# Two-block YOCO trunk: gated linear attention, differential attention, and two FFNs

A Trainium2 kernel in Tile, and a series of changes to it. Each change is traced through the code, then its result is given.

The kernel carries 256 tokens of width 2048 through two mixer and FFN blocks. Weights arrive by `nc.sync.dma_start` in five "raw" tiles; ScalarE (VectorE for the first) casts each to a float32r `hi`, VectorE (GpSimd for some) subtracts to get `lo`, and rings of nine `hi` and `lo` tiles feed TensorE, which forms hi·hi, hi·lo and lo·hi. On the fast slices a pair of column chunks takes seven products, kinds "a" to "d", from sums of weights and from prepared forms of the activations. These products gather in six `acc` PSUM tiles and one `tp` tile (`duo_apart` takes a second `tp` tile for plain products), and `early` and `late` combine the banks. Tile orders all accesses by data dependencies and slots, while `defer`/`tick` set the order of the code and `issue_after` adds issue-order edges.

## The inputs

The reference program's inputs, by name, type and shape:

~~~text
x: float32 [1, 256, 2048]
rel_bias_table: float32 [32, 8]
kv_norm_g: float32 [2048]
w_kv: float32 [2048, 4096]
gla_w_in: float32 [1, 2048, 6160]
gla_w_fgate: float32 [1, 16, 1024]
gla_b_fgate: float32 [1, 1024]
gla_norm_g: float32 [1, 512]
gla_w_out: float32 [1, 2048, 2048]
diff_w_q: float32 [1, 2048, 2048]
diff_lam_q1: float32 [1, 128]
diff_lam_k1: float32 [1, 128]
diff_lam_q2: float32 [1, 128]
diff_lam_k2: float32 [1, 128]
diff_subln_g: float32 [1, 256]
diff_w_out: float32 [1, 2048, 2048]
pre_mix_g: float32 [2, 2048]
post_mix_g: float32 [2, 2048]
pre_ffn_g: float32 [2, 2048]
post_ffn_g: float32 [2, 2048]
ffn_w_gate_up: float32 [2, 2048, 11264]
ffn_w_down: float32 [2, 5632, 2048]
~~~

## The kernel

This version passes the check below. Parts that the changes do not touch are left out, as marked.

~~~python
import math
from contextlib import ExitStack, contextmanager
import numpy as np
import concourse.bass as bass
import concourse.tile as tile
from concourse import mybir
from concourse._compat import with_exitstack
from concourse.masks import make_identity
F32 = mybir.dt.float32
F32R = mybir.dt.float32r
U8 = mybir.dt.uint8
AF = mybir.ActivationFunctionType
ALU = mybir.AluOpType
AX = mybir.AxisListType
P = 128
D = 2048
SEQ = 256
KT = D // P
C = 512
D_FF = 5632
GLA_HEADS = 4
GLA_DK = 1024
GATE_RANK = 16
RANKS = 3 * GATE_RANK
GATE_TAU = 16.0
CHUNK = 64
DIFF_HEADS = 8
DIFF_HD = 128
REL_BUCKETS = 32
REL_MAX_EXACT = 16
REL_MAX_DIST = 128
EPS = 1e-6
NEG = -1.0e30
LAMBDA_INIT = 0.8 - 0.6 * math.exp(-0.3 * 1)
FF_GROUPS = ((0, 1), (2, 3), (4, 5), (6, 7), (8,), (9, 10))
FAST_MIX = (0, 2, 4, 6)
FAST_FFN = (0, 2, 3, 4, 5, 6)
FAST_SECOND = (0, 2, 4, 6)
FAST_OUT = (0, 2, 3, 5)
FAST_V = (0, 2, 4, 5)
SKEW, LAST_SKEW = 7, 8
CHAIN = (3, 4, 5, 6)
FIRST_X = {1: [(1, 0), (0, 1)], 3: [(1, 1)], 5: [(0, 2)], 7: [(1, 2)], 9: [(0, 3)], 11: [(1, 3)]}
NRAW, NRING = 5, 9
EARLY_BEHIND, LATE_BEHIND, DOWN_BEHIND, GATE_BEHIND = 3, 3, 0, 0
NEW_SUMS = ('w_g',)
V_BEGIN, V_EVERY, V_Q = 16, 3, 1
def ffn_pairs(c):
    return FAST_SECOND if c == 1 else FAST_FFN
def ffn_steps():
    steps, waiting = [], []
    for grp in FF_GROUPS:
        for n, c in enumerate(grp):
            steps.append(("up", c))
            if waiting and (n or len(grp) > 1):
                steps.append(waiting.pop(0))
        if len(grp) == 1:
            steps.append(waiting.pop(0))
            waiting.append(("down", grp, (0, 1, 2, 3)))
        else:
            steps.append(("down", grp, (0, 1)))
            waiting.append(("down", grp, (2, 3)))
    return steps + waiting
def down_order(grp, chunks):
    if len(grp) == 2 and chunks == (0, 1):
        return [(c, half + s) for half in (0, 2) for c in chunks for s in range(2)]
    return [(c, s) for c in chunks for s in range(2 * len(grp))]
def weight_stream():
    out = []
    def chunk(name, n, ns=8, s0=0):
        out.extend((name, (n, s0 + s), "plain") for s in range(ns))
    def block(name, n):
        out.extend((name, (n, s), "plain") for s in range(2))
    def duo(c1, c2, fast):
        for s in range(8):
            if s in fast:
                out.extend(("duo", (c1, c2, s), kind) for kind in ("a", "b", "c", "d"))
            else:
                out.extend((name, (n, s), "plain") for name, n in (c1, c2))
    def ffn(i):
        for kind, which, *chunks in ffn_steps():
            if kind == "down":
                out.extend((f"w_d{i}", (c, 2 * which[0] + s), "plain") for c, s in down_order(which, *chunks))
            elif which == 0:
                chunk(f"w_gu{i}", 0)
                chunk(f"w_gu{i}", 11)
            else:
                duo((f"w_gu{i}", which), (f"w_gu{i}", 11 + which), ffn_pairs(which))
    chunk("gla_w_r", 0)
    out.append(("gla_w_lr", (0, 0), "beside"))
    for h in range(GLA_HEADS):
        for name in ("gla_w_k", "gla_w_q"):
# ... lines 93 to 95 left out
    for h in range(1, GLA_HEADS):
        duo(("gla_w_v", h), ("gla_w_r", h), FAST_MIX)
    def middle_duo(name, fast):
        chunk(name, 0)
        duo((name, 1), (name, 2), fast)
        chunk(name, 3)
# ... lines 102 to 111 left out
    return out
def load_list(stream):
    out = []
    for name, idx, kind in stream:
        if kind in ("plain", "beside"):
            out.append((name, idx))
        elif kind == "a":
            out.extend((name, (n, idx[2])) for name, n in idx[:2])
    return out
class Split:
    def __init__(self, tiles):
        self.tiles = tiles
    def part(self, kt, n, sl, which):
        tile, k = self.tiles[kt // 8], kt % 8
        return tile[:, k : k + n, which, sl]
    def hi(self, kt, sl=slice(None)):
        return self.part(kt, 1, sl, 0)[:, 0, :]
    def lo(self, kt, sl=slice(None)):
        return self.part(kt, 1, sl, 1)[:, 0, :]
    def tokens(self, kt, b):
        sl = slice(b * P, (b + 1) * P)
        return self.hi(kt, sl), self.lo(kt, sl)
    def both(self, kt):
        return self.tiles[kt // 8][:, kt % 8, :, :].rearrange("p w t -> p (w t)")
class Forms:
    def __init__(self, pairs, always, tile):
        self.pairs, self.tiles, self.d = pairs, [tile], None
        self.plain = [k for k in range(KT) if k // 2 not in always]
    def all(self, i, p):
        return self.tiles[i // 4][:, i % 4, p, :, :]
    def fast(self, i, which):
        return tuple(self.all(i, p)[:, which, :] for p in range(2))
    def diff(self, kt):
        return tuple(self.d[:, self.plain.index(kt), p, :] for p in range(2))
class Trunk:
    def __init__(self, ctx, tc, t):
        self.ctx, self.tc, self.nc, self.t = ctx, tc, tc.nc, t
        def pool(name, **kw):
            return ctx.enter_context(tc.tile_pool(name=name, bufs=1, **kw))
# ... lines 151 to 156 left out
        self.n = 0
        self.later = []
        self.stream = weight_stream()
        self.loads = load_list(self.stream)
        self.n_used = self.n_done = 0
        self.subs = {}
        self.split_off = None
        self.parts = {}
        self.raws = {}
        self.n_dma = self.n_conv = self.n_take = self.n_free = 0
        self.pool_lo = set()
        self.n_narrow = 0
        self.cap = 2
        self.ident = self.const.tile([P, P], F32, tag="ident", name="ident")
    def uid(self, s):
        self.n += 1
        return f"{s}_{self.n}"
    def acc(self):
        return self.psum.tile([P, C], F32, tag="acc", name=self.uid("acc"), bufs=6)
    def tp(self):
        return self.psum.tile([P, 4, P], F32, tag="tp", name=self.uid("tp"), bufs=2)
    def scratch(self):
        return self.hs.tile([P, C], F32, tag="hs", name=self.uid("hs"), bufs=3)
    def stat(self, w=4):
        return self.const.tile([P, w], F32, tag=f"stat{w}", name=self.uid("st"), bufs=8)
    def keep(self, name, w=1):
        return self.const.tile([P, w], F32, tag=name, name=name)
    def whole(self, i, shape, name, dt=F32):
        return self.big.tile(shape, dt, tag=f"big{i}", name=name)
    def pair(self, i, what):
        return Split([self.whole(2 * i + j, [P, KT // 2, 2, SEQ], f"{what}_{j}", F32R) for j in range(2)])
    def urgent(self, fn):
        def run(*a):
            with self.tc.high_priority():
                fn(*a)
        return run
    def defer(self, ticks, fn):
        self.later.append([ticks, fn])
    def tick(self):
        for e in self.later:
            e[0] -= 1
        due = [e for e in self.later if e[0] <= 0]
        self.later = [e for e in self.later if e[0] > 0]
        for e in due:
            e[1]()
    def load(self):
        name, idx = self.loads[self.n_dma]
        raw = self.ring.tile([P, 1024], F32, tag="raw", name=self.uid("raw"), bufs=NRAW)
        self.nc.sync.dma_start(raw, self.t[name][idx])
        self.raws[self.n_dma] = raw
        self.n_dma += 1
    def raw(self):
        if self.n_dma == self.n_used:
            self.load()
        self.n_used += 1
        return self.raws.pop(self.n_used - 1)
    def places(self, w):
        if w == 1024:
            return [self.ring.tile([P, w], F32R, tag=n, name=self.uid(n), bufs=NRING) for n in ("hi", "lo")]
# ... lines 216 to 220 left out
        return [pool.tile([P, w], F32R, tag=n + "5", name=self.uid(n), bufs=bufs) for n in ("hi", "lo")]
    def split_halves(self, src):
        nc = self.nc
        hi, lo = self.places(2 * C)
        for j in range(2):
            sl = slice(j * C, (j + 1) * C)
            nc.vector.tensor_copy(hi[:, sl], src[:, sl])
            nc.vector.tensor_tensor(out=lo[:, sl], in0=src[:, sl], in1=hi[:, sl].bitcast(F32), op=ALU.subtract)
        return hi, lo
    def split(self, src, gp=False):
        nc = self.nc
        w = src.shape[-1]
        hi, lo = self.places(w)
        cast = nc.scalar.copy(hi, src)
        eng = nc.gpsimd if gp else nc.vector
        with self.past(self.split_off):
            rest = eng.tensor_tensor(out=lo, in0=src, in1=hi.bitcast(F32), op=ALU.subtract)
        if not gp:
            self.parts[self.n_conv] = cast.ins, rest.ins
        return hi, lo
    def split_beside(self, src):
        hi = self.places(1024)[0]
        self.nc.scalar.copy(hi, src)
        h, v = (a[:, : KT * RANKS].rearrange("p (k r) -> p k r", k=KT) for a in (hi, src))
        self.nc.vector.tensor_tensor(
            out=h[:, :, 2 * GATE_RANK :], in0=v[:, :, 2 * GATE_RANK :], in1=h[:, :, :GATE_RANK].bitcast(F32),
            op=ALU.subtract,
        )
        return hi
    def sums(self):
        nc = self.nc
        r1, r2 = self.pending
        t2 = self.narrow[0].tile([P, C], F32, tag="sum", name=self.uid("sum"))
        def add(out, in0, in1):
            nc.vector.tensor_tensor(out=out, in0=in0, in1=in1, op=ALU.add)
        add(r1[:, :C], r1[:, :C], r2[:, :C])
        add(r2[:, :C], r2[:, :C], r2[:, C:])
        add(t2, r1[:, :C], r2[:, C:])
        add(r1[:, C:], t2, r1[:, C:])
        self.pending = r1, r2, t2
    def add(self, out, in0, in1):
        return self.nc.vector.tensor_tensor(out=out, in0=in0, in1=in1, op=ALU.add)
    def convert_ffn(self, kind):
        if kind == "a":
            self.pending = self.raw(), self.raw()
            return self.split(self.pending[0])
        if kind == "b":
            r1, r2 = self.pending
            t1 = self.narrow[0].tile([P, C], F32, tag="sum", name=self.uid("sum"))
            self.pending = r1, r2, t1
            with self.tc.issue_after(self.parts[self.n_conv - 1][1]):
                self.add(t1, r1[:, :C], r2[:, :C])
            self.add(r2[:, :C], r2[:, :C], r2[:, C:])
            self.add(r1[:, :C], t1, r2[:, C:])
            self.add(r1[:, C:], r1[:, :C], r1[:, C:])
            return self.split(r2)
        r1, r2, t1 = self.pending
        return self.split(r1 if kind == "c" else t1)
    def convert(self):
        n = self.n_conv
        kind = self.stream[n][2]
        self.n_done += kind in ("plain", "beside", "c", "b")
        if kind == "plain":
            self.subs[n] = self.split(self.raw(), n in self.pool_lo) if n else self.split_halves(self.raw())
        elif kind == "beside":
            self.subs[n] = self.split_beside(self.raw())
        elif self.stream[n][1][0][0][:3] in NEW_SUMS:
            self.subs[n] = self.convert_ffn(kind)
        elif kind == "a":
            self.pending = self.raw(), self.raw()
            self.subs[n] = self.split(self.pending[0])
        else:
            if kind == "b":
                self.sums()
            self.subs[n] = self.split(self.pending["cbd".index(kind)])
        self.n_conv += 1
    def pump(self):
        n = len(self.stream)
        while self.n_conv < min(n, self.n_free + NRING, self.n_take + self.cap):
            self.convert()
            while self.n_dma < min(len(self.loads), self.n_done + NRAW):
                self.load()
    def take(self, name, idx, kind="plain"):
        n = self.n_take
        assert self.stream[n] == (name, idx, kind), (self.stream[n], name, idx, kind)
        self.n_take += 1
        self.pump()
        return self.subs.pop(n)
    @contextmanager
    def behind(self, ahead):
        made = [n for n in self.parts if n < self.n_take + ahead]
        if not made or not ahead:
            yield
            return
        cast, rest = self.parts[max(made)]
        with self.tc.issue_after(cast), self.tc.issue_after(rest):
            yield
    def free(self):
        self.n_free += 1
        self.cap += self.n_free >= 8
        self.pump()
    def mm_act(self, ps, aT, b, s, wp, ns, onto=False):
        nc = self.nc
        whi, wlo = wp
        for j in range(2):
            kt = 2 * s + j
            ah = aT.hi(kt, slice(b * P, (b + 1) * P))
            al = aT.lo(kt, slice(b * P, (b + 1) * P))
            rh = whi[:, j * C : (j + 1) * C]
            rl = wlo[:, j * C : (j + 1) * C]
            nc.tensor.matmul(ps, ah, rh, start=(kt == 0 and not onto), stop=False, skip_group_check=onto)
            nc.tensor.matmul(ps, ah, rl, start=False, stop=False, skip_group_check=onto)
            nc.tensor.matmul(ps, al, rh, start=False, stop=(kt == 2 * ns - 1), skip_group_check=onto)
    def chunk_act(self, aT, w, n, ns, evac, s0=0, head=0, tail=0, hook=None):
        ps = [self.acc(), self.acc()]
        subs = {}
# ... lines 337 to 361 left out
        for s in range(ns - tail, ns):
            subs[s] = self.take(w, (n, s0 + s))
            self.mm_act(ps[0], aT, 0, s, subs[s], ns)
            self.tick()
        evac(0, ps[0])
        for s in range(ns - tail, ns):
            self.mm_act(ps[1], aT, 1, s, subs[s], ns)
            self.free()
            self.tick()
        evac(1, ps[1])
    def down_act(self, aT, w, s0, order, ns, evac, skew=0, base=None):
        ps, taken = {}, {}
        def run(u, b):
            c, s = order[u]
            if c not in ps:
                ps[c] = [self.acc(), self.acc()]
                if base:
                    for i in range(2):
                        self.nc.scalar.copy(ps[c][i], base(c, i))
            if not b:
                taken[u] = self.take(w, (c, s0 + s))
            self.mm_act(ps[c][b], aT, b, s, taken[u], ns, base is not None)
            if s == ns - 1:
                evac(c, b, ps[c][b])
            if b:
                self.free()
            self.tick()
        n = len(order) - skew
        for u in range(n):
            run(u, 0)
            run(u, 1)
        for b in range(2):
            for u in range(n, len(order)):
                run(u, b)
    def triple(self, ps, a, w, j, first, last):
        nc = self.nc
        ah, al = a
        wh, wl = (t[:, j * C : (j + 1) * C] for t in w)
        nc.tensor.matmul(ps, ah, wh, start=first, stop=False)
        nc.tensor.matmul(ps, ah, wl, start=False, stop=False)
        nc.tensor.matmul(ps, al, wh, start=False, stop=last)
    def duo_act(self, aT, forms, fast, c1, c2, early, late):
        ps = [self.acc() for _ in range(6)] + [self.tp().rearrange("p j t -> p (j t)")]
        for s in range(8):
            k1, k2 = 2 * s, 2 * s + 1
            if s in fast:
                f = forms.pairs.index(s)
                plan = {
                    "a": ((0, (k1, 0)), (1, (k2, 0))),
                    "b": ((6, (f, 2)), (2, (f, 3))),
                    "c": ((4, (f, 0)), (3, (k2, 1))),
                    "d": ((5, (f, 1)),),
                }
                first, last = s == fast[0], s == fast[-1]
                for kind, prods in plan.items():
                    wp = self.take("duo", (c1, c2, s), kind)
                    for j, (bank, (i, which)) in enumerate(prods):
                        plain = kind == "a" or bank == 3
                        a = aT.tokens(i, which) if plain else forms.fast(i, which)
                        stop = last and bank in (0, 5, 6)
                        self.triple(ps[bank], a, wp, j, first, stop)
                    self.free()
                    if kind != "d":
                        self.tick()
                if last:
                    with self.behind(EARLY_BEHIND):
                        early(ps)
                continue
            for (w, n), pair in ((c1, ((1, 0), (3, 1))), (c2, ((4, 1), (2, 2)))):
                wp = self.take(w, (n, s))
                for bank, which in pair:
                    for j in range(2):
                        a = forms.diff(k1 + j) if which == 2 else aT.tokens(k1 + j, which)
                        self.triple(ps[bank], a, wp, j, False, s == 7 and j == 1)
                    if s == 7:
                        with self.behind(LATE_BEHIND):
                            late(bank, ps)
                    if bank in (2, 3):
                        self.free()
                    self.tick()
    def duo_apart(self, aT, forms, fast, chunks, early, late):
        ps = {}
        def add(bank, a, wp, j, last):
            first = bank not in ps
            if first:
                ps[bank] = self.acc() if bank < 6 else self.tp().rearrange("p j t -> p (j t)")
            self.triple(ps[bank], a, wp, j, first, last)
        for s in range(8):
            k1, k2 = 2 * s, 2 * s + 1
            if s not in fast:
                for (w, n), banks in zip(chunks, ((1, 3), (2, 7))):
                    wp = self.take(w, (n, s))
                    for b, bank in enumerate(banks):
                        for j in range(2):
                            add(bank, aT.tokens(k1 + j, b), wp, j, s == 7 and j == 1)
                        if b:
                            self.free()
                        if s == 7:
                            with self.behind(LATE_BEHIND):
                                late(bank, ps)
                        self.tick()
                continue
            f, last = forms.pairs.index(s), s == fast[-1]
            new = chunks[0][0][:3] in NEW_SUMS
            plan = {
                "a": ((0, aT.tokens(k1, 0)), (1, aT.tokens(k2, 0))),
                "b": ((6, forms.fast(f, 2)), (2, forms.fast(f, 3))),
                "c": ((5 if new else 4, forms.fast(f, 1 if new else 0)), (3, aT.tokens(k2, 1))),
                "d": ((4 if new else 5, forms.fast(f, 0 if new else 1)),),
            }
            for kind, prods in plan.items():
                wp = self.take("duo", (*chunks, s), kind)
                for j, (bank, a) in enumerate(prods):
                    add(bank, a, wp, j, last and bank in (0, 4, 5, 6))
                self.free()
                if kind != "d":
                    self.tick()
            if last:
                with self.behind(EARLY_BEHIND):
                    early(ps)
    def rest_of(self, forms, i, name):
        rest = self.whole(i, [P, KT, 2, P], name, F32R)
        m = 4 * max(len(forms.pairs) - 4, 0)
        if m:
            forms.tiles.append(rest[:, :m, :, :].rearrange("p (f w) h t -> p f h w t", w=4))
        n = m + len(forms.plain)
        forms.d = rest[:, m:n, :, :]
        rooms = self.narrow[2]
        room = rest[:, n : n + 4 * rooms, :, :].rearrange("p (r w) h t -> p r (w h t)", w=2)
        self.room = [(room[:, 2 * i, :], room[:, 2 * i + 1, :]) for i in range(rooms)]
    def build_forms(self, aT, forms, rooms):
        nc = self.nc
        def op(out, in0, in1, how):
            nc.vector.tensor_tensor(out=out, in0=in0, in1=in1, op=how)
        def split(dst, src):
            hi, lo = dst
            nc.scalar.copy(hi, src)
            op(lo, src, hi.bitcast(F32), ALU.subtract)
# ... lines 500 to 539 left out
    def summed(self, out, p=P):
        def evac(ps):
            half = self.scratch()[:p, :SEQ]
            self.nc.scalar.copy(half, ps[:p, SEQ:])
            self.nc.vector.tensor_tensor(out=out, in0=ps[:p, :SEQ], in1=half, op=ALU.add)
        return evac
# ... lines 546 to 569 left out
    def square(self, src, acc):
        junk = self.hs.tile([P, C], F32, tag="junk", name=self.uid("junk"), bufs=1)
        self.nc.scalar.activation(junk[:, : src.shape[-1]], src, AF.Square, accum_out=acc)
    def gain(self, vec, c):
        g = self.hs.tile([P, C], F32, tag="gain", name=self.uid("gain"), bufs=2)
        self.nc.sync.dma_start(g, vec[:, c * C : (c + 1) * C].partition_broadcast(P))
        return g
    @contextmanager
    def past(self, ins):
        if ins is None:
            yield
            return
        with self.tc.issue_after(ins):
            yield
    def scaled_T(self, dst, b, c, xc, gi, plain=None):
        nc = self.nc
        tp = self.tp()
        for j in range(4):
            nc.tensor.transpose(tp[:, j, :], xc[:, j * P : (j + 1) * P], self.ident)
        hi, lo = (dst.part(4 * c, 4, slice(b * P, (b + 1) * P), i) for i in range(2))
        g = [self.gcols[:, gi * KT + 4 * c + j : gi * KT + 4 * c + j + 1] for j in range(4)]
        for j in range(4):
            nc.scalar.activation(hi[:, j, :], tp[:, j, :], AF.Copy, scale=g[j])
        for j in range(4):
            last = nc.vector.scalar_tensor_tensor(
                out=lo[:, j, :], in0=tp[:, j, :], scalar=g[j], in1=hi[:, j, :].bitcast(F32),
                op0=ALU.mult, op1=ALU.subtract,
            )
        if plain is not None and b == 0:
            self.split_off = last.ins
        if plain is not None:
            nc.scalar.copy(plain[:, 4 * c : 4 * c + 4, b * P : (b + 1) * P], tp)
    def scaled(self, dst, kt, xt, gi):
        nc = self.nc
# ... lines 604 to 609 left out
    def x_square(self, ss, b, c):
        self.square(self.x[:, b, c * C : (c + 1) * C], ss[:, c : c + 1])
    def row_rstd(self, rs, name):
# ... lines 613 to 618 left out
        r = self.const.tile([P, SEQ], F32, tag="row_rstd", name=name)
        nc.scalar.copy(r, ps[:, :2, :].rearrange("p b t -> p (b t)"))
        return r
    def add_norm(self, fgs, b, ss):
        nc = self.nc
        rs = self.rstd(ss, D, 4)
        def pieces():
            for c, fg in enumerate(fgs):
                xc = self.x[:, b, c * C : (c + 1) * C]
                nc.vector.scalar_tensor_tensor(out=xc, in0=fg, scalar=rs, in1=xc, op0=ALU.mult, op1=ALU.add)
                yield xc
        return pieces()
    def keep_busy(self, n, rhs):
        ps = self.acc()
        for i in range(n):
            self.nc.tensor.matmul(ps[:, :P], self.ones, rhs, start=True, stop=True)
    def setup(self):
# ... lines 636 to 638 left out
        self.gcols = const.tile([P, 5 * KT], F32, tag="gcols", name="gcols")
        def load_x(b, c):
            sl = slice(c * C, (c + 1) * C)
            nc.sync.dma_start(self.x[:, b, sl], t["x"][b * P : (b + 1) * P, sl])
# ... lines 643 to 654 left out
        self.ones = const.tile([P, P], F32, tag="ones", name="ones")
# ... lines 656 to 658 left out
        mh = const.tile([P, 1], F32, tag="mhalf", name="mhalf")
        nc.gpsimd.memset(mh, -0.5)
        self.mhalf = mh
        self.scan_mask = const.tile([P, C], F32, tag="scan_mask", name="scan_mask")
# ... lines 663 to 668 left out
        self.tri = const.tile([P, P], U8, tag="tri8", name="tri8")
        nc.vector.tensor_copy(self.tri, tri)
    def setup_diff(self):
        nc, t = self.nc, self.t
        const = self.const
        lv = const.tile([P, 4, P], F32, tag="scan_mask", name="lam_vecs")
        for i, name in enumerate(("q1", "k1", "q2", "k2")):
            nc.sync.dma_start(lv[:, i, :], t["diff_lam_" + name].partition_broadcast(P))
        st = const.tile([P, 8], F32, tag="lamst", name="lam_st")
# ... lines 678 to 687 left out
        tab = const.tile([REL_BUCKETS + 1, DIFF_HEADS], F32, tag="tab", name="tab")
# ... lines 689 to 694 left out
        self.bias_dram = self.dram.tile([DIFF_HEADS, P, 384], F32, tag="bias", name="bias_dram")
        vec = self.dram.tile([DIFF_HEADS, 384], F32, tag="bias_vec", name="bias_vec")
# ... lines 697 to 700 left out
        self.subg = const.tile([P, SEQ], F32, tag="subg", name="subg")
# ... lines 702 to 721 left out
    def gla_decays_2(self, e, decs, h, t1, t2):
# ... lines 723 to 734 left out
        decs[h] = self.const.tile([P, 8], F32, tag="dec", name=f"dec{h}", bufs=2)
        self.defer(2, lambda: self.gla_decays_3(e, decs[h], t1, t2))
    def gla_decays_3(self, e, dec, t1, t2):
        nc = self.nc
        for i, (src, sc) in enumerate(((t1, 1.0), (t1, -1.0), (t2, 1.0))):
# ... lines 740 to 748 left out
        def v4(a):
            return a.rearrange("p (g e t) -> p g e t", g=4, e=2)
# ... lines 751 to 797 left out
    def gla(self, gp, hT, rs):
        nc, t = self.nc, self.t
        self.bf = gp.tile([P, 8], F32, tag="bf", name="bf")
        gn = gp.tile([P, C], F32, tag="gnorm", name="gnorm")
# ... lines 802 to 805 left out
        def r_chunk(hook):
            sr = s5[:, :2, :]
            def gated(b, ps):
                nc.scalar.activation(sr[:, b, :], ps, AF.Silu, scale=rs[b])
                nc.vector.tensor_tensor(out=sr[:, b, :], in0=sr[:, b, :], in1=gn, op=ALU.mult)
            def evac(b, ps):
                self.defer(3, lambda: gated(b, ps))
# ... lines 813 to 846 left out
        def two(i, n):
            return s3[:, i, : 2 * n].rearrange("p (j t) -> p j t", j=2)
        ki, kc, qd, kx, qx = two(0, SEQ), two(1, SEQ), two(2, SEQ), two(3, P), two(4, P)
        ats = [gp.tile([P, 3, P], F32, tag=f"at{h}", name=f"at{h}") for h in range(GLA_HEADS)]
        decs = {}
        def decays(h):
            self.gla_decays(exps[h % 2], decs, glr, h)
# ... lines 854 to 881 left out
        def evac_v(b, ps):
            nc.scalar.activation(v[:, b, :], ps, AF.Identity, scale=rs[b])
        def rest_of_forms():
            self.rest_of(forms, 3, "mix_rest")
            for i, step in enumerate(diffs):
                self.defer(1 + i, step)
# ... lines 888 to 900 left out
        def normed(h, b):
            nc.vector.scalar_tensor_tensor(
                out=o_n[:, b, :], in0=o_n[:, b, :], scalar=self.rstd(sss[b], C, 1), in1=srs[h][:, b, :],
                op0=ALU.mult, op1=ALU.mult,
            )
        def out_T(h, b):
            if len(oT.tiles) == 1 and h == 2:
                oT.tiles.append(self.whole(3, [P, KT // 2, 2, SEQ], "gla_oT1", F32R))
            self.split_T(oT, 4 * h, o_n[:, b, :], b)
        def heads(h):
            for b in range(2):
                self.defer(3 + b, lambda b=b: att_v(h, b))
                self.defer(6 + b, lambda b=b: normed(h, b))
                if h != 2:
                    self.defer(8 + b, lambda b=b: out_T(h, b))
# ... lines 916 to 920 left out
        return oT
    def gla_duo(self, hT, forms, h, s5, v, gn, rs):
        nc = self.nc
        sr = s5[:, 2 * (h % 2) : 2 * (h % 2) + 2, :]
        made = []
        def op(out, in0, in1, how):
            nc.vector.tensor_tensor(out=out, in0=in0, in1=in1, op=how)
        def early(ps):
            made.extend((self.scratch(), self.scratch()))
            w, x = made
            nc.scalar.copy(v[:, 0, :], ps[0])
            op(w, ps[5], v[:, 0, :], ALU.subtract)
            op(x, ps[6], w, ALU.subtract)
        def gated(b, src):
            nc.scalar.activation(sr[:, b, :], src, AF.Silu, scale=rs[b])
            self.defer(1, lambda: op(sr[:, b, :], sr[:, b, :], gn, ALU.mult))
        def late(bank, ps):
            w, x = made
            if bank == 1:
                op(v[:, 0, :], ps[1], v[:, 0, :], ALU.add)
                nc.scalar.activation(v[:, 0, :], v[:, 0, :], AF.Identity, scale=rs[0])
            elif bank == 3:
                op(v[:, 1, :], ps[3], x, ALU.add)
                nc.scalar.activation(v[:, 1, :], v[:, 1, :], AF.Identity, scale=rs[1])
            elif bank == 4:
                op(x, ps[4], x, ALU.subtract)
                op(w, ps[4], w, ALU.add)
                gated(1, x)
            else:
                op(w, ps[2], w, ALU.add)
                gated(0, w)
        self.duo_act(hT, forms, FAST_MIX, ("gla_w_v", h), ("gla_w_r", h), early, late)
        return sr
    def proj_out(self, aT, w, post, after, name, i, narrow, begin, reload_at, reload):
        nc = self.nc
        ss = [self.stat(), self.stat()]
# ... lines 957 to 960 left out
        def op(out, in0, in1, how):
            nc.vector.tensor_tensor(out=out, in0=in0, in1=in1, op=how)
        def part(b, c):
            if not f:
                f.append(self.whole(5, [P, 2, D], name))
            return f[0][:, b, c * C : (c + 1) * C]
        def next_gain(c):
            gains[c] = self.gain(post, c)
        def form_steps():
            forms.tiles = [self.whole(i, [P, 4, 2, 4, P], f"{name}_fast", F32R)]
            self.rest_of(forms, i + 1, f"{name}_rest")
            rooms = [(part(0, 2 + i % 2), part(1, 2 + i % 2)) for i in range(6)]
            for j, step in enumerate(self.build_forms(aT, forms, rooms)[0]):
                self.defer(1 + 3 * j, step)
        def evac(c):
            def run(b, ps):
                op(part(b, c), ps, gains[c], ALU.mult)
                self.square(ps, ss[b][:, c : c + 1])
                if c == 3:
                    after(b, self.add_norm([part(b, i) for i in range(4)], b, ss[b]))
            return run
# ... lines 982 to 986 left out
        made = []
        def early(ps):
            made.extend((self.scratch(), self.scratch()))
            v, y = made
            p1, x = part(0, 1), part(1, 1)
            nc.scalar.copy(p1, ps[0])
            op(v, ps[5], p1, ALU.subtract)
            op(x, ps[6], v, ALU.subtract)
            op(y, ps[4], x, ALU.subtract)
            op(v, ps[4], v, ALU.add)
        def late(bank, ps):
            b, c = {1: (0, 1), 3: (1, 1), 2: (0, 2), 7: (1, 2)}[bank]
            fc = part(b, c)
            op(fc, ps[bank], fc if c == 1 else made[b], ALU.add)
            self.square(fc, ss[b][:, c : c + 1])
            op(fc, fc, gains[c], ALU.mult)
        self.duo_apart(aT, forms, FAST_OUT, ((w, 1), (w, 2)), early, late)
        self.defer(5, lambda: next_gain(3))
        self.chunk_act(aT, w, 3, 8, self.urgent(evac(3)), tail=SKEW)
    def gated_duo(self, hT, forms, w, c, rs, new_sg):
        nc = self.nc
        made = []
        def op(out, in0, in1, how):
            nc.vector.tensor_tensor(out=out, in0=in0, in1=in1, op=how)
        def gated(b, up):
            sg = made[0]
            nc.vector.scalar_tensor_tensor(
                out=sg[:, b, :], in0=up, scalar=rs[b], in1=sg[:, b, :], op0=ALU.mult, op1=ALU.mult
            )
        def early(ps):
            made.extend((new_sg(), self.scratch(), self.scratch()))
            sg, v, y = made
            nc.scalar.copy(sg[:, 0, :], ps[0])
            op(v, ps[5], sg[:, 0, :], ALU.subtract)
            op(sg[:, 1, :], ps[6], v, ALU.subtract)
            op(y, ps[4], sg[:, 1, :], ALU.subtract)
            op(v, ps[4], v, ALU.add)
        def late(bank, ps):
            sg, v, y = made
            if bank in (1, 3):
                b = bank // 2
                op(sg[:, b, :], ps[bank], sg[:, b, :], ALU.add)
                nc.scalar.activation(sg[:, b, :], sg[:, b, :], AF.Silu, scale=rs[b])
            else:
                b, part = (0, v) if bank == 2 else (1, y)
                op(part, ps[bank], part, ALU.add)
                gated(b, part)
        self.duo_apart(hT, forms, ffn_pairs(c), ((w, c), (w, 11 + c)), early, late)
        return made[0]
    def ffn(self, fp, hT, rs, gi, wgu, wd, post, after, name, reload, side=None):
        nc = self.nc
        self.narrow, self.n_narrow = (fp, 2, 2), 0
        forms = Forms(FAST_FFN, range(8), self.whole(4, [P, 4, 2, 4, P], f"{name}_fast", F32R))
        self.rest_of(forms, 2 * gi + 1, f"{name}_rest")
        temp = self.whole(5, [P, 4, C], f"{name}_temp")
        rooms = [(temp[:, 2 * (i % 2), :], temp[:, 2 * (i % 2) + 1, :]) for i in range(len(FAST_FFN) + 1)]
        steps = sum(self.build_forms(hT, forms, rooms), [])
        ss = [self.stat(), self.stat()]
        gTs, gains = {}, {}
        first, last = FF_GROUPS[0], FF_GROUPS[-1]
        def gate_T(sg, c):
            grp = next(g for g in FF_GROUPS if c in g)
            if c == grp[0]:
# ... lines 1050 to 1053 left out
        def new_sg():
            return fp.tile([P, 2, C], F32, tag="sg", name=self.uid("sg"))
        def gated_first():
            sg = new_sg()
            def evac_gate(b, ps):
                nc.scalar.activation(sg[:, b, :], ps, AF.Silu, scale=rs[b])
            def evac_up(b, ps):
                nc.vector.scalar_tensor_tensor(
                    out=sg[:, b, :], in0=ps, scalar=rs[b], in1=sg[:, b, :], op0=ALU.mult, op1=ALU.mult
                )
# ... lines 1064 to 1068 left out
        def evac(grp, c, b, ps):
            fc = part(c, b)
            if grp != last:
                nc.scalar.copy(fc, ps)
                return
            self.square(ps, ss[b][:, c : c + 1])
            nc.vector.tensor_tensor(out=fc, in0=ps, in1=gains[c], op=ALU.mult)
            if c == 3:
                after(b, self.add_norm([part(i, b) for i in range(4)], b, ss[b]))
        def part(c, b):
            return f[0][:, b, c * C : (c + 1) * C]
        f = []
        plan = ffn_steps()
        for n, (kind, which, *chunks) in enumerate(plan):
            if kind == "up":
                sg = self.gated_duo(hT, forms, wgu, which, rs, new_sg) if which else gated_first()
                follow = plan[n + 1]
                wait = 4
                if follow[0] == "down" and which not in follow[1]:
                    wait = 2 * len(down_order(*follow[1:])) + 1
                self.defer(wait, lambda sg=sg, c=which: gate_T(sg, c))
                continue
            chunks, skew = chunks[0], 0
            if not f:
                f.append(self.whole(5, [P, 2, D], name))
                if side:
                    self.defer(5, side)
            if which == last:
                if chunks[0] == 0:
                    reload()
                else:
                    skew = LAST_SKEW
                for c in chunks:
                    gains[c] = self.gain(post, c)
            def done(c, b, ps, grp=which):
                if skew:
                    self.urgent(evac)(grp, c, b, ps)
                else:
                    with self.behind(DOWN_BEHIND):
                        evac(grp, c, b, ps)
            base = None if which == first else part
            self.down_act(gTs[which], wd, 2 * which[0], down_order(which, chunks), 2 * len(which), done, skew, base)
    def values(self, vp, aT, rs, i, steps, every):
# ... lines 1112 to 1114 left out
        self.narrow, self.n_narrow = (vp, 3, 0), 0
        def part(b, c):
            return v[:, b, c * C : (c + 1) * C]
        def op(out, in0, in1, how):
            nc.vector.tensor_tensor(out=out, in0=in0, in1=in1, op=how)
        def form_steps():
            forms.tiles = [self.whole(i, [P, 4, 2, 4, P], "v_fast", F32R)]
            rooms = [(part(0, 1 + n % 2), part(1, 1 + n % 2)) for n in range(5)]
            for n, step in enumerate(self.build_forms(aT, forms, rooms)[0]):
                self.defer(1 + V_EVERY * n, step)
        def evac(c):
            def run(b, ps):
                nc.scalar.activation(part(b, c), ps, AF.Identity, scale=rs[b])
            return run
        self.defer(V_BEGIN, form_steps)
        self.chunk_act(aT, "w_v", 0, 8, evac(0), head=SKEW)
        made = []
        def early(ps):
            made.extend((self.scratch(), self.scratch()))
            u, y = made
            p1, x = part(0, 1), part(1, 1)
            nc.scalar.copy(p1, ps[0])
            op(u, ps[5], p1, ALU.subtract)
            op(x, ps[6], u, ALU.subtract)
            op(y, ps[4], x, ALU.subtract)
            op(u, ps[4], u, ALU.add)
        def late(bank, ps):
            b, c = {1: (0, 1), 3: (1, 1), 2: (0, 2), 7: (1, 2)}[bank]
            vc = part(b, c)
            op(vc, ps[bank], vc if c == 1 else made[b], ALU.add)
            nc.scalar.activation(vc, vc, AF.Identity, scale=rs[b])
# ... lines 1146 to 1152 left out
    def diff_stages(self, dp, oT, q, kT, v, h):
        nc = self.nc
        ctx = {}
        bias = dp.tile([P, SEQ], F32, tag="bias", name=f"bias{h}")
        src = self.bias_dram[h]
        nc.sync.dma_start(bias, bass.AP(tensor=src.tensor, offset=src.offset + 127, ap=[[383, P], [1, SEQ]]))
        def scores():
            ctx["s"] = []
            for b in range(2):
# ... lines 1162 to 1168 left out
                s = dp.tile([P, 2, n], F32, tag=f"s{b}", name=f"s{h}_{b}")
# ... lines 1170 to 1189 left out
        def a_T():
# ... lines 1191 to 1194 left out
            ctx["aT"] = dp.tile([P, 3, P], F32, tag="aT", name=f"aT{h}")
# ... lines 1196 to 1225 left out
        for subs, fn in ((3, scores), (6, combine), (9, a_T), (11, att_v), (13, normed), (14, out_T)):
            self.defer(subs, self.urgent(fn) if h == DIFF_HEADS - 1 else fn)
    def norm_to(self, dst, gi, rs, name, plain=None):
        def after(b, xs):
            xc = []
# ... lines 1231 to 1237 left out
    def run(self):
# ... lines 1239 to 1243 left out
        def reload(src, name):
            self.x = self.whole(4, [P, 2, D], name)
            for b in range(2):
                nc.sync.dma_start(self.x[:, b, :], src[b])
        with tc.tile_pool(name="gla", bufs=1) as gp:
            oT = self.gla(gp, hT, rs)
            rs = []
            x_mix0 = self.dram.tile([2, P, D], F32, tag="x_mix0", name="x_mix0")
            hT = Split([])
            norm = self.norm_to(hT, 1, rs, "rs_ffn0_")
            def stored(b, xs, hT=hT, norm=norm):
                hT.tiles = hT.tiles or self.pair(0, "h_ffn0").tiles
                norm(b, xs)
                self.defer(4, lambda: nc.sync.dma_start(x_mix0[b], self.x[:, b, :]))
# ... lines 1258 to 1261 left out
        x_dram = self.dram.tile([2, P, D], F32, tag="x_dram", name="x_dram")
        hkv, rs_kv = [], []
        with tc.tile_pool(name="ffn0", bufs=1) as fp:
# ... lines 1265 to 1273 left out
        def q_norm(kt):
            i = kt // 8
            hq.tiles[i] = hq.tiles[i] or self.whole(2 + 2 * i, [P, KT // 2, 2, SEQ], f"h_q{i}", F32R)
            self.scaled(hq, kt, self.xT[:, kt, :], 3)
        q_steps = [lambda kt=(i + 8) % KT: q_norm(kt) for i in range(KT)]
        with tc.tile_pool(name="values", bufs=1) as vp:
            v = self.values(vp, hkv[0], rs_kv, 2, q_steps, 1)
        with tc.tile_pool(name="diff", bufs=1) as dp:
# ... lines 1282 to 1294 left out
            for h in range(DIFF_HEADS):
                q = dp.tile([P, 2, SEQ], F32, tag="q", name=f"q{h}", bufs=2)
# ... lines 1297 to 1308 left out
            x_mix1 = self.dram.tile([2, P, D], F32, tag="x_mix1", name="x_mix1")
            norm = self.norm_to(hT, 4, rs, "rs_ffn1_")
            def stored(b, xs):
                hT.tiles = hT.tiles or self.pair(1, "h_ffn1").tiles
                norm(b, xs)
                self.defer(4, lambda: nc.sync.dma_start(x_mix1[b], self.x[:, b, :]))
# ... lines 1315 to 1318 left out
        with tc.tile_pool(name="ffn1", bufs=1) as fp:
            def store(b, xs):
                for c, xc in enumerate(xs):
                    nc.sync.dma_start(t["out"][b * P : (b + 1) * P, c * C : (c + 1) * C], xc)
            self.ffn(fp, hT, rs, 0, "w_gu1", "w_d1", t["post_ffn_g"][1:2], store, "f_ffn1", lambda: reload(x_mix1, "x_ffn1"))
@with_exitstack
def yoco_trunk(ctx: ExitStack, tc: tile.TileContext, tensors):
    Trunk(ctx, tc, tensors).run()
def _act(w):
    k, n = w.shape
    return w.reshape(k // 256, 2, P, n // C, C).transpose(3, 0, 2, 1, 4).reshape(n // C, k // 256, P, 1024)
def _wst(w):
    k, n = w.shape
    return w.reshape(2, 8, P, n // P, P).transpose(3, 0, 2, 1, 4).reshape(n // P, 2, P, 1024)
# ... lines 1333 to 1385 left out
def kernel(**inputs):
# ... lines 1387 to 1391 left out
    for name, a in _layout(inputs).items():
        a = np.ascontiguousarray(a)
        arrays[f"in_{name}_dram"] = a
        tensors[name] = nc.dram_tensor(
            f"in_{name}_dram", a.shape, mybir.dt.from_np(a.dtype), kind="ExternalInput"
        ).ap()
    tensors["out"] = nc.dram_tensor("out_0_dram", (SEQ, D), F32, kind="ExternalOutput").ap()
# ... lines 1399 to 1403 left out
~~~

## The check

Each version is built for the chip and then run in the instruction-level simulator with its race detector on. The run must end, and the outputs must be finite and agree with the reference within bounds. A version can fail by a data race (a PSUM bank conflict among them), a semaphore race, a deadlock, NaN or inf, wrong values, a read of memory that it has not written, or a refusal by the build. The simulator fills memory that was never written with NaN and refuses most reads of bytes that still belong to an earlier tile. Tile gives a tile its slot at its first write; tiles of one tag take their slots in the order in which the code first writes them, while other ready work may be reordered; a deadlock over slots is found when the kernel is built.

## Change 1, to the kernel above

~~~diff
--- before.py
+++ after.py
@@ -43,7 +43,7 @@
 FIRST_X = {1: [(1, 0), (0, 1)], 3: [(1, 1)], 5: [(0, 2)], 7: [(1, 2)], 9: [(0, 3)], 11: [(1, 3)]}
 NRAW, NRING = 5, 9
 EARLY_BEHIND, LATE_BEHIND, DOWN_BEHIND, GATE_BEHIND = 3, 3, 0, 0
-NEW_SUMS = ('w_g',)
+FAST_KINDS = ("a", "b", "d", "c")
 V_BEGIN, V_EVERY, V_Q = 16, 3, 1
 def ffn_pairs(c):
     return FAST_SECOND if c == 1 else FAST_FFN
@@ -74,7 +74,7 @@
     def duo(c1, c2, fast):
         for s in range(8):
             if s in fast:
-                out.extend(("duo", (c1, c2, s), kind) for kind in ("a", "b", "c", "d"))
+                out.extend(("duo", (c1, c2, s), kind) for kind in FAST_KINDS)
             else:
                 out.extend((name, (n, s), "plain") for name, n in (c1, c2))
     def ffn(i):
@@ -160,7 +160,7 @@
         self.loads = load_list(self.stream)
         self.n_used = self.n_done = 0
         self.subs = {}
-        self.split_off = None
+        self.turned = self.split_off = None
         self.parts = {}
         self.raws = {}
         self.n_dma = self.n_conv = self.n_take = self.n_free = 0
@@ -247,35 +247,27 @@
             op=ALU.subtract,
         )
         return hi
-    def sums(self):
-        nc = self.nc
-        r1, r2 = self.pending
-        t2 = self.narrow[0].tile([P, C], F32, tag="sum", name=self.uid("sum"))
-        def add(out, in0, in1):
-            nc.vector.tensor_tensor(out=out, in0=in0, in1=in1, op=ALU.add)
-        add(r1[:, :C], r1[:, :C], r2[:, :C])
-        add(r2[:, :C], r2[:, :C], r2[:, C:])
-        add(t2, r1[:, :C], r2[:, C:])
-        add(r1[:, C:], t2, r1[:, C:])
-        self.pending = r1, r2, t2
     def add(self, out, in0, in1):
-        return self.nc.vector.tensor_tensor(out=out, in0=in0, in1=in1, op=ALU.add)
-    def convert_ffn(self, kind):
+        self.nc.vector.tensor_tensor(out=out, in0=in0, in1=in1, op=ALU.add)
+    def convert_fast(self, kind):
         if kind == "a":
-            self.pending = self.raw(), self.raw()
-            return self.split(self.pending[0])
+            r1, r2 = self.raw(), self.raw()
+            self.pending = r1, r2
+            return self.split(r1)
         if kind == "b":
             r1, r2 = self.pending
             t1 = self.narrow[0].tile([P, C], F32, tag="sum", name=self.uid("sum"))
+            self.add(t1, r1[:, :C], r2[:, :C])
             self.pending = r1, r2, t1
-            with self.tc.issue_after(self.parts[self.n_conv - 1][1]):
-                self.add(t1, r1[:, :C], r2[:, :C])
+        r1, r2, t1 = self.pending
+        if kind == "b":
             self.add(r2[:, :C], r2[:, :C], r2[:, C:])
             self.add(r1[:, :C], t1, r2[:, C:])
+            return self.split(r2)
+        if kind == "d":
+            return self.split(t1)
             self.add(r1[:, C:], r1[:, :C], r1[:, C:])
-            return self.split(r2)
-        r1, r2, t1 = self.pending
-        return self.split(r1 if kind == "c" else t1)
+        return self.split(r1)
     def convert(self):
         n = self.n_conv
         kind = self.stream[n][2]
@@ -284,15 +276,8 @@
             self.subs[n] = self.split(self.raw(), n in self.pool_lo) if n else self.split_halves(self.raw())
         elif kind == "beside":
             self.subs[n] = self.split_beside(self.raw())
-        elif self.stream[n][1][0][0][:3] in NEW_SUMS:
-            self.subs[n] = self.convert_ffn(kind)
-        elif kind == "a":
-            self.pending = self.raw(), self.raw()
-            self.subs[n] = self.split(self.pending[0])
         else:
-            if kind == "b":
-                self.sums()
-            self.subs[n] = self.split(self.pending["cbd".index(kind)])
+            self.subs[n] = self.convert_fast(kind)
         self.n_conv += 1
     def pump(self):
         n = len(self.stream)
@@ -409,8 +394,8 @@
                 plan = {
                     "a": ((0, (k1, 0)), (1, (k2, 0))),
                     "b": ((6, (f, 2)), (2, (f, 3))),
-                    "c": ((4, (f, 0)), (3, (k2, 1))),
-                    "d": ((5, (f, 1)),),
+                    "d": ((4, (f, 0)),),
+                    "c": ((5, (f, 1)), (3, (k2, 1))),
                 }
                 first, last = s == fast[0], s == fast[-1]
                 for kind, prods in plan.items():
@@ -421,7 +406,7 @@
                         stop = last and bank in (0, 5, 6)
                         self.triple(ps[bank], a, wp, j, first, stop)
                     self.free()
-                    if kind != "d":
+                    if kind != "c":
                         self.tick()
                 if last:
                     with self.behind(EARLY_BEHIND):
@@ -462,19 +447,18 @@
                         self.tick()
                 continue
             f, last = forms.pairs.index(s), s == fast[-1]
-            new = chunks[0][0][:3] in NEW_SUMS
             plan = {
                 "a": ((0, aT.tokens(k1, 0)), (1, aT.tokens(k2, 0))),
                 "b": ((6, forms.fast(f, 2)), (2, forms.fast(f, 3))),
-                "c": ((5 if new else 4, forms.fast(f, 1 if new else 0)), (3, aT.tokens(k2, 1))),
-                "d": ((4 if new else 5, forms.fast(f, 0 if new else 1)),),
+                "d": ((4, forms.fast(f, 0)),),
+                "c": ((5, forms.fast(f, 1)), (3, aT.tokens(k2, 1))),
             }
             for kind, prods in plan.items():
                 wp = self.take("duo", (*chunks, s), kind)
                 for j, (bank, a) in enumerate(prods):
                     add(bank, a, wp, j, last and bank in (0, 4, 5, 6))
                 self.free()
-                if kind != "d":
+                if kind != "c":
                     self.tick()
             if last:
                 with self.behind(EARLY_BEHIND):
@@ -585,7 +569,8 @@
         nc = self.nc
         tp = self.tp()
         for j in range(4):
-            nc.tensor.transpose(tp[:, j, :], xc[:, j * P : (j + 1) * P], self.ident)
+            last = nc.tensor.transpose(tp[:, j, :], xc[:, j * P : (j + 1) * P], self.ident)
+        self.turned = last.ins
         hi, lo = (dst.part(4 * c, 4, slice(b * P, (b + 1) * P), i) for i in range(2))
         g = [self.gcols[:, gi * KT + 4 * c + j : gi * KT + 4 * c + j + 1] for j in range(4)]
         for j in range(4):
~~~

The change replaces `sums` and `convert_ffn` with one `convert_fast`, takes the fast kinds in the order a, b, d, c, re-pairs banks 4 and 5 to match, and records `self.turned`. Two things are to be checked: whether `r1[:, C:]` holds its full sum when kind "c" splits `r1`, and whether banks 4 and 5 multiply the forms with the sums that `early` expects.

Kind "b" writes `r1[:, :C] + r2[:, :C]` to `t1`, adds `r2[:, C:]` into `r2[:, :C]`, stores `t1 + r2[:, C:]` in `r1[:, :C]` and returns `self.split(r2)`. The fourth sum, `self.add(r1[:, C:], r1[:, :C], r1[:, C:])`, stands under `if kind == "d":` after `return self.split(t1)`, where no path reaches it. Kind "c" splits all 1024 columns of `r1`, and the upper 512 still hold the weights as loaded. In the kernel above, `sums` and `convert_ffn` both leave all four halves of the two raw tiles summed there.

Kind "d" multiplies `t1` by form 0 into bank 4, and kind "c" multiplies `r1[:, :C]` by form 1 into bank 5. Those are the pairs that `early` and `late` expect, and both kinds' products end before `early` is called.

The second product of "c" goes to bank 3 with tokens 128 to 255 of `k2`. It lacks the product with `r1[:, :C]` on each fast slice, four in `FAST_MIX` and six in `FAST_FFN`. `late` adds `ps[3]` into the result for those tokens, so the values are wrong.

Verdict: it gives wrong values.

Result: the version gave wrong values.

~~~text
output 0 (1, 256, 2048): relative error 6.098e-01 (under 2e-2 is asked for); farthest at (0, 229, 982): 5.893433094024658 for -3.063871145248413
~~~

## Change 2, to the kernel above

~~~diff
--- before.py
+++ after.py
@@ -72,7 +72,14 @@
     def block(name, n):
         out.extend((name, (n, s), "plain") for s in range(2))
     def duo(c1, c2, fast):
+        apart = c1[0][:4] == "w_gu"
+        kept = [s for s in range(7) if s not in fast] if apart else []
         for s in range(8):
+            if s == 7:
+                out.extend((c2[0], (c2[1], s), "plain") for s in kept)
+            if s in kept:
+                out.append((c1[0], (c1[1], s), "plain"))
+                continue
             if s in fast:
                 out.extend(("duo", (c1, c2, s), kind) for kind in ("a", "b", "c", "d"))
             else:
@@ -393,13 +400,72 @@
         for b in range(2):
             for u in range(n, len(order)):
                 run(u, b)
-    def triple(self, ps, a, w, j, first, last):
+    def duo_seeded(self, aT, forms, fast, chunks, early, late):
+        ps, held = {}, []
+        (w1, n1), (w2, n2) = chunks
+        def bank_of(bank):
+            if bank not in ps:
+                ps[bank] = self.tp().rearrange("p j t -> p (j t)") if bank in (2, 6) else self.acc()
+                return True
+            return False
+        def add(bank, a, wp, j, last, onto=False):
+            first = bank_of(bank)
+            self.triple(ps[bank], a, wp, j, first and not onto, last, onto)
+        def plain(bank, s, b, wp, last, onto=False):
+            for j in range(2):
+                add(bank, aT.tokens(2 * s + j, b), wp, j, last and j == 1, onto)
+            if last:
+                with self.behind(LATE_BEHIND):
+                    late(bank, ps)
+            self.tick()
+        for s in range(7):
+            k1, k2 = 2 * s, 2 * s + 1
+            if s not in fast:
+                wp = self.take(w1, (n1, s))
+                for b, bank in enumerate((1, 3)):
+                    plain(bank, s, b, wp, False)
+                self.free()
+                held.append(s)
+                continue
+            f, last = forms.pairs.index(s), s == fast[-1]
+            plan = {
+                "a": ((0, aT.tokens(k1, 0)), (1, aT.tokens(k2, 0))),
+                "b": ((6, forms.fast(f, 2)), (2, forms.fast(f, 3))),
+                "c": ((5, forms.fast(f, 1)), (3, aT.tokens(k2, 1))),
+                "d": ((4, forms.fast(f, 0)),),
+            }
+            for kind, prods in plan.items():
+                wp = self.take("duo", (*chunks, s), kind)
+                for j, (bank, a) in enumerate(prods):
+                    add(bank, a, wp, j, last and bank in (0, 4, 5, 6))
+                self.free()
+                if kind != "d":
+                    self.tick()
+            if last:
+                bank_of(7)
+                with self.behind(EARLY_BEHIND):
+                    early(ps)
+        kept = [(s, self.take(w2, (n2, s))) for s in held]
+        for s, wp in kept:
+            plain(2, s, 0, wp, False)
+        wp = self.take(w1, (n1, 7))
+        for b, bank in enumerate((1, 3)):
+            plain(bank, 7, b, wp, True)
+        for s, wp2 in kept:
+            plain(7, s, 1, wp2, False, True)
+            self.free()
+        self.free()
+        wp = self.take(w2, (n2, 7))
+        plain(2, 7, 0, wp, True)
+        plain(7, 7, 1, wp, True, True)
+        self.free()
+    def triple(self, ps, a, w, j, first, last, onto=False):
         nc = self.nc
         ah, al = a
         wh, wl = (t[:, j * C : (j + 1) * C] for t in w)
-        nc.tensor.matmul(ps, ah, wh, start=first, stop=False)
-        nc.tensor.matmul(ps, ah, wl, start=False, stop=False)
-        nc.tensor.matmul(ps, al, wh, start=False, stop=last)
+        nc.tensor.matmul(ps, ah, wh, start=first, stop=False, skip_group_check=onto)
+        nc.tensor.matmul(ps, ah, wl, start=False, stop=False, skip_group_check=onto)
+        nc.tensor.matmul(ps, al, wh, start=False, stop=last, skip_group_check=onto)
     def duo_act(self, aT, forms, fast, c1, c2, early, late):
         ps = [self.acc() for _ in range(6)] + [self.tp().rearrange("p j t -> p (j t)")]
         for s in range(8):
@@ -1014,24 +1080,25 @@
                 out=sg[:, b, :], in0=up, scalar=rs[b], in1=sg[:, b, :], op0=ALU.mult, op1=ALU.mult
             )
         def early(ps):
-            made.extend((new_sg(), self.scratch(), self.scratch()))
-            sg, v, y = made
+            made.extend((new_sg(), self.scratch()))
+            sg, v = made
             nc.scalar.copy(sg[:, 0, :], ps[0])
             op(v, ps[5], sg[:, 0, :], ALU.subtract)
             op(sg[:, 1, :], ps[6], v, ALU.subtract)
-            op(y, ps[4], sg[:, 1, :], ALU.subtract)
+            op(ps[7], ps[4], sg[:, 1, :], ALU.subtract)
             op(v, ps[4], v, ALU.add)
         def late(bank, ps):
-            sg, v, y = made
+            sg, v = made
             if bank in (1, 3):
                 b = bank // 2
                 op(sg[:, b, :], ps[bank], sg[:, b, :], ALU.add)
                 nc.scalar.activation(sg[:, b, :], sg[:, b, :], AF.Silu, scale=rs[b])
+            elif bank == 2:
+                op(v, ps[bank], v, ALU.add)
+                gated(0, v)
             else:
-                b, part = (0, v) if bank == 2 else (1, y)
-                op(part, ps[bank], part, ALU.add)
-                gated(b, part)
-        self.duo_apart(hT, forms, ffn_pairs(c), ((w, c), (w, 11 + c)), early, late)
+                gated(1, ps[bank])
+        self.duo_seeded(hT, forms, ffn_pairs(c), ((w, c), (w, 11 + c)), early, late)
         return made[0]
     def ffn(self, fp, hT, rs, gi, wgu, wd, post, after, name, reload, side=None):
         nc = self.nc
~~~

The change routes the gated FFN pairs through a new `duo_seeded`, reorders their weight stream, puts bank 2 in a `tp` tile and seeds `ps[7]` from VectorE. Two things are to be checked: whether the `tp` and `sg` slots can be released in the order `gate_T` and `early` need, and whether the matmuls into `ps[7]` add onto the value that `early` wrote.

`new_sg` takes tag "sg" from a pool with `bufs=1`, and `tp()` has `bufs=2`. After chunk 0 comes step ("up", 1), so `gate_T` for chunk 0 is deferred by `wait = 4`. In `duo_seeded` at s = 0, kind "b" gives banks 6 and 2 a `tp` tile each. Kinds "a", "b" and "c" tick three times, and `plain` for bank 1 at s = 1 ticks the fourth. Only then does `gate_T` transpose chunk 0's `sg` into `gTs`, so its `tp` tile comes after those two in the tag.

Bank 6 is last read by `op(sg[:, 1, :], ps[6], v, ALU.subtract)` in `early`, which writes a new `sg`. The only "sg" slot belongs to chunk 0 until `gate_T` has read it. Bank 2 waits for `late`, which needs `v`, computed from the new `sg[:, 0, :]`. Thus `gate_T` waits for `tp`, `tp` for `early`, and `early` for `gate_T`.

Matmuls into `ps[7]` run with `start` false and add where written-bits are set; VectorE leaves those bits alone. The seed reads `sg[:, 1, :]`, so it stands behind the same closed circle.

Verdict: it deadlocks.

Result: the version deadlocked.

~~~text
DeadlockException: Deadlock detected!
Tile gain_1871_9472 (needed by I-9473, InstDMACopy from kernel.py::641) is waiting for a slot of tag 'gain' of pool 'hs' (bufs=2); all of that tag's slots are held by gain_1835_9290, gain_1836_9292.
Tile x_ffn0_9287 (needed by I-9288, InstDMACopy from kernel.py::1314) is waiting for a slot of tag 'big4' of pool 'big' (bufs=1); all of that tag's slots are held by f_ffn0_fast_3648.
Tile tp_757_4141 (needed by I-4142, InstMatmult from kernel.py::616) is waiting for a slot of tag 'tp' of pool 'psum' (bufs=2); all of that tag's slots are held by tp_743_4093, tp_744_4097.
Tile sg_799_4334 (needed by I-4336, InstTensorCopy from kernel.py::1085) is waiting for a slot of tag 'sg' of pool 'ffn0' (bufs=1); all of that tag's slots are held by sg_673_3653.
[cut]
~~~

## Change 3, to the kernel above

~~~diff
--- before.py
+++ after.py
@@ -375,12 +375,9 @@
             c, s = order[u]
             if c not in ps:
                 ps[c] = [self.acc(), self.acc()]
-                if base:
-                    for i in range(2):
-                        self.nc.scalar.copy(ps[c][i], base(c, i))
             if not b:
                 taken[u] = self.take(w, (c, s0 + s))
-            self.mm_act(ps[c][b], aT, b, s, taken[u], ns, base is not None)
+            self.mm_act(ps[c][b], aT, b, s, taken[u], ns)
             if s == ns - 1:
                 evac(c, b, ps[c][b])
             if b:
@@ -424,8 +421,7 @@
                     if kind != "d":
                         self.tick()
                 if last:
-                    with self.behind(EARLY_BEHIND):
-                        early(ps)
+                    early(ps)
                 continue
             for (w, n), pair in ((c1, ((1, 0), (3, 1))), (c2, ((4, 1), (2, 2)))):
                 wp = self.take(w, (n, s))
@@ -434,8 +430,7 @@
                         a = forms.diff(k1 + j) if which == 2 else aT.tokens(k1 + j, which)
                         self.triple(ps[bank], a, wp, j, False, s == 7 and j == 1)
                     if s == 7:
-                        with self.behind(LATE_BEHIND):
-                            late(bank, ps)
+                        late(bank, ps)
                     if bank in (2, 3):
                         self.free()
                     self.tick()
~~~

The change removes the copy of `base` into the banks in `down_act`, starts every accumulation there afresh, and drops `behind` around `early` and `late` in `duo_act`. Two things are to be checked: whether the partial sums of earlier groups in `f` still reach the final `evac`, and whether `early` and `late` in `duo_act` stay correctly ordered and free of slot deadlock without `behind`.

`FF_GROUPS` has six groups over 11 chunks, and `down_act` runs for each with `base = None if which == first else part`. In `evac`, a group other than `last` executes `nc.scalar.copy(fc, ps)`, which overwrites its piece of `f`. The carrying step was the copy of `base(c, i)` into the bank followed by matmuls with `onto` true. Now `base` is unused, and `mm_act` runs with `onto` false, so `start` is true at `kt == 0`. The Trainium skill's PSUM page says such a first matmul clears the written-bits and overwrites.

Each group therefore replaces the sum of the groups before it. For group (9, 10), `evac` squares `ps` and multiplies `ps` by `gains[c]` without reading the old `f`. Only 2 of 11 chunks reach `add_norm`, in both FFNs.

In `duo_act`, `early` still reads banks 0, 5 and 6 after their last matmul, and `late` reads `made` after `early`; Tile tracks those accesses. `behind` added only NoSync edges to conversions, so its removal takes predecessors away and closes no circle of slots. The output misses most of each FFN.

Verdict: it gives wrong values.

Result: the version gave wrong values.

~~~text
output 0 (1, 256, 2048): relative error 8.618e-01 (under 2e-2 is asked for); farthest at (0, 158, 1899): -8.054003715515137 for 1.3912463188171387
~~~

## Change 4, to the kernel above

~~~diff
--- before.py
+++ after.py
@@ -160,7 +160,7 @@
         self.loads = load_list(self.stream)
         self.n_used = self.n_done = 0
         self.subs = {}
-        self.split_off = None
+        self.turned = self.split_off = None
         self.parts = {}
         self.raws = {}
         self.n_dma = self.n_conv = self.n_take = self.n_free = 0
@@ -424,8 +424,7 @@
                     if kind != "d":
                         self.tick()
                 if last:
-                    with self.behind(EARLY_BEHIND):
-                        early(ps)
+                    early(ps)
                 continue
             for (w, n), pair in ((c1, ((1, 0), (3, 1))), (c2, ((4, 1), (2, 2)))):
                 wp = self.take(w, (n, s))
@@ -434,8 +433,7 @@
                         a = forms.diff(k1 + j) if which == 2 else aT.tokens(k1 + j, which)
                         self.triple(ps[bank], a, wp, j, False, s == 7 and j == 1)
                     if s == 7:
-                        with self.behind(LATE_BEHIND):
-                            late(bank, ps)
+                        late(bank, ps)
                     if bank in (2, 3):
                         self.free()
                     self.tick()
@@ -457,8 +455,7 @@
                         if b:
                             self.free()
                         if s == 7:
-                            with self.behind(LATE_BEHIND):
-                                late(bank, ps)
+                            late(bank, ps)
                         self.tick()
                 continue
             f, last = forms.pairs.index(s), s == fast[-1]
@@ -585,7 +582,8 @@
         nc = self.nc
         tp = self.tp()
         for j in range(4):
-            nc.tensor.transpose(tp[:, j, :], xc[:, j * P : (j + 1) * P], self.ident)
+            last = nc.tensor.transpose(tp[:, j, :], xc[:, j * P : (j + 1) * P], self.ident)
+        self.turned = last.ins
         hi, lo = (dst.part(4 * c, 4, slice(b * P, (b + 1) * P), i) for i in range(2))
         g = [self.gcols[:, gi * KT + 4 * c + j : gi * KT + 4 * c + j + 1] for j in range(4)]
         for j in range(4):
~~~

The change calls `early` and `late` in `duo_act`, and `late` in `duo_apart`, without `behind`, and stores the last transpose of `scaled_T` in `self.turned`. Two things are to be checked: whether tile dependencies alone order those calls against the banks, scratch tiles and weight conversions without deadlock, and whether `split_off` still receives the last VectorE instruction after `last` is bound twice.

`duo_act` holds six `acc` tiles and one `tp` tile. `early` reads banks 0, 5 and 6 after their last matmuls at s = 6, and writes two of the three "hs" scratch tiles. At s = 7 `late` runs for banks 1, 3, 4 and 2, each after the triple that ends its bank. Bank 3 reads `x` before bank 4 overwrites it, and bank 2 updates `w` after bank 4 has. In `duo_apart` the order is 1, 3, 2, 7, each call combining its bank with a tile that `early` wrote.

All of these are reads and writes of tiles, which Tile orders with semaphores. `behind` added NoSync edges to the cast and subtraction of a conversion; no data passes from that conversion into `early` or `late`. Dropping them gives no instruction a new predecessor, and the order of first writes within each tag is unchanged, so no slot circle can form.

In `scaled_T`, `self.turned = last.ins` stores the fourth transpose and emits nothing. The later loop rebinds `last` to each `nc.vector.scalar_tensor_tensor`, and `self.split_off = last.ins` stands after that loop. It still receives the fourth VectorE instruction, so `past` queues the subtraction behind the same one.

Verdict: it passes the check.

Result: the version passed the check.

## Change 5, to the kernel above

~~~diff
--- before.py
+++ after.py
@@ -457,17 +457,15 @@
                         if b:
                             self.free()
                         if s == 7:
-                            with self.behind(LATE_BEHIND):
-                                late(bank, ps)
+                            late(bank, ps)
                         self.tick()
                 continue
             f, last = forms.pairs.index(s), s == fast[-1]
-            new = chunks[0][0][:3] in NEW_SUMS
             plan = {
                 "a": ((0, aT.tokens(k1, 0)), (1, aT.tokens(k2, 0))),
                 "b": ((6, forms.fast(f, 2)), (2, forms.fast(f, 3))),
-                "c": ((5 if new else 4, forms.fast(f, 1 if new else 0)), (3, aT.tokens(k2, 1))),
-                "d": ((4 if new else 5, forms.fast(f, 0 if new else 1)),),
+                "c": ((4, forms.fast(f, 0)), (3, aT.tokens(k2, 1))),
+                "d": ((5, forms.fast(f, 1)),),
             }
             for kind, prods in plan.items():
                 wp = self.take("duo", (*chunks, s), kind)
~~~

The change gives every `duo_apart` call the same plan, with kind "c" feeding bank 4 and "d" bank 5, and calls `late` there without `behind`. Two things are to be checked: whether banks 4 and 5 pair each form with the sum that `convert_ffn` or `sums` leaves in `r1` and the "sum" tile, and whether `late` stays correctly ordered without the `behind` edges.

`convert` still sends every duo whose first name begins with `w_g` to `convert_ffn`. There kind "b" writes `r1[:, :C] + r2[:, :C]` to `t1`, and `t1 + r2[:, C:]` to `r1[:, :C]`. Kind "c" splits `r1` and kind "d" splits `t1`. So "c" carries the three-term sum in its first half, and "d" the two-term sum. `sums` leaves them the other way round: two terms in `r1[:, :C]`, three in `t2`.

The one plan left in `duo_apart` suits `sums`: "c" feeds bank 4 with form 0, "d" feeds bank 5 with form 1. For `gated_duo` the names are `w_gu0` and `w_gu1`, so bank 4 gets form 0 times three terms and bank 5 gets form 1 times two. On each fast slice bank 4 has form 0 times `r2[:, C:]` too much, and bank 5 lacks form 1 times it. `early` combines both banks into `sg`, `v` and `y`, for chunks 1 to 10 of each FFN.

`late` still follows `early` and its own bank's last matmul through tile dependencies; `behind` gave only issue order. The gated values are wrong.

Verdict: it gives wrong values.

Result: the version gave wrong values.

~~~text
output 0 (1, 256, 2048): relative error 9.100e-01 (under 2e-2 is asked for); farthest at (0, 190, 175): -7.86775541305542 for 2.816761016845703
~~~
